# A change to a kernel

A Trainium2 kernel in raw Bass. Each change is traced through the code before it is run; then its result is given, and at the end why.

## The inputs

From the reference program:

~~~python
D_MODEL = 1024
BATCH = 1
SEQ = 512
DEPTH = 1
HEAD_DIM = 64
BRANCH_W = D_MODEL // 4
N_BRANCH = 4
N_HEADS = BRANCH_W // HEAD_DIM
SC_K = 3
SB_BLOCK = 128
SSM_GROUPS = 2
SSM_STATE = 64
SSM_CONV_K = 4
SSM_CHUNK = 256
SSM_CONV_DIM = BRANCH_W + 2 * SSM_GROUPS * SSM_STATE
MOBA_BLOCK = 256
MOBA_TOPK = 3
MOBA_QCHUNK = 128
SEQ_MULTIPLE = 256
FFN_HIDDEN = ((8 * D_MODEL + 3 * 256 - 1) // (3 * 256)) * 256
RMS_EPS = 1e-6
W_A_IN = 3 * BRANCH_W
W_B_IN = 3 * BRANCH_W
W_C_IN = BRANCH_W + SSM_CONV_DIM + N_HEADS
W_D_IN = 3 * BRANCH_W
W_G_IN = N_BRANCH * D_MODEL
IN_SPLITS = [W_A_IN, W_A_IN + W_B_IN, W_A_IN + W_B_IN + W_C_IN,
             W_A_IN + W_B_IN + W_C_IN + W_D_IN]
N_IN = W_A_IN + W_B_IN + W_C_IN + W_D_IN + W_G_IN
CHUNK = 64
EPS = 1e-6
ATT_HEADS = 16
ATT_KV_HEADS = 2
ATT_GROUP = ATT_HEADS // ATT_KV_HEADS
ATT_WIDTH = ATT_HEADS * HEAD_DIM
KV_WIDTH = ATT_KV_HEADS * HEAD_DIM
WINDOW = 128
WINDOW_CHUNKS = WINDOW // CHUNK
ROPE_THETA = 500000.0
def setup_inputs(seed=0):
    out = dict(first_inputs(seed))
    for name, value in second_inputs(seed + 1).items():
        if name != "x":
            out[name + "_2"] = value
    return out
def setup_inputs(seed=0):
    import zlib
    import numpy as np
    out = dict(_drawn_inputs(seed))
    spreads = {}
    factors = {'ssm_conv_b': 4.486,
     'ssm_norm_g': 6.155,
     'norm2_g': 4.616,
     'final_g': 2.75,
     'norm_g_2': 3.039,
     'b_merge_2': 24.563,
     'att_sinks_2': 64.0,
     'sg_b_2': 2.889,
     'sg_ln_g_2': 8.0,
     'sg_ln_b_2': 28.96}
    for name, (base, spread) in spreads.items():
        noise = np.random.default_rng([zlib.crc32(name.encode()), seed]).standard_normal(out[name].shape)
        drawn = base * np.exp(spread * noise) if base else spread * noise
        out[name] = __import__('jax').numpy.asarray(drawn.astype(out[name].dtype))
    for name, factor in factors.items():
        out[name] = (out[name] * factor).astype(out[name].dtype)
    return out
~~~

## The kernel

This version passes the check below. Parts that the changes do not touch are left out, as marked.

~~~python
import numpy as np
import concourse.bass as bass
from concourse import mybir
from contextlib import ExitStack
SEQ, DM = 512, 1024
P = 128
KD = DM // P
TT = SEQ // P
HEADS, DH = 4, 64
BW = HEADS * DH
FFN = 2816
FT = FFN // P
# ... lines 13 to 28 left out
for _n, _w in (("g1", 8), ("ca", 6), ("cw", 16), ("cb", 4), ("ng", 2), ("dsk", 2), ("g2", 8), ("fg", 8),
               ("ng2", 8), ("bm", 16), ("fg2", 8), ("sink", 16), ("dtb", 4), ("alog", 4),
# ... lines 31 to 40 left out
def build_program(nc, x, par, cst1, cst2a, w_in, w_branch, w_o, w_gu, w_down, w_in2, sg_w, sg_b, ln_g,
# ... lines 42 to 46 left out
    ctx = ExitStack()
    with ctx:
        base = (nc.sbuf_base + 31) // 32 * 32
        def place(name, shape, kb, dt=f32):
            return nc.alloc_sbuf_tensor_at(name, shape, dt, offset=base + int(kb * KB))
        sems = {}
        def sem(name):
            if name not in sems:
                sems[name] = ctx.enter_context(nc.semaphore(name))
            return sems[name]
# ... lines 57 to 69 left out
        Z0 = 116.0
# ... lines 71 to 112 left out
        msq = place("msq", [P, 2, SEQ], Z0 + 28)
        mrs = place("mrs", [P, 2, SEQ], Z0 + 24)
        acc0 = place("acc0", [P, SEQ], Z0)
        sq0 = place("sq0", [P, 2, SEQ], Z0 + 2)
        ah = place("ah", [P, 8, SEQ], Z0, f32r)
        al = place("al", [P, 8, SEQ], Z0 + 16, f32r)
        fg_t = place("fg_t", [P, 2, SEQ], Z0 + 64)
        fu_t = place("fu_t", [P, 2, SEQ], Z0 + 68)
        acc1 = place("acc1", [P, SEQ], Z0 + 32)
        acc2 = place("acc2", [P, SEQ], Z0 + 34)
        sq1 = place("sq1", [P, 2, SEQ], Z0 + 36)
        sq2 = place("sq2", [P, 2, SEQ], Z0 + 40)
        r1 = place("r1", [P, SEQ], Z0 + 44)
        r2 = place("r2", [P, SEQ], Z0 + 46)
        cs2 = place("cs2", [P, 2, SEQ], 48)
        lng = place("lng", [P, DM], 52)
        lnb = place("lnb", [P, DM], 56)
        ath = place("ath", [P, KD, SEQ], Z0, f32r)
        atl = place("atl", [P, KD, SEQ], Z0 + 16, f32r)
        sgh = place("sgh", [P, KD, SEQ], Z0, f32r)
        sgl = place("sgl", [P, KD, SEQ], Z0 + 16, f32r)
        vg = place("vg", [P, TT, DM], Z0 + 32)
# ... lines 135 to 140 stand in the diff
        za = place("za", [P, 4, SEQ], Z0 + 56)
        za_last = place("za_last", [P, 2, SEQ], Z0 + 28)
        k2 = place("k2", [P, 2, SEQ], Z0 + 64)
        v2 = place("v2", [P, TT, GW], Z0 + 68)
        wp = place("wp", [P, 3, 2, 256], Z0 + 70)
        wpt = place("wpt", [P, 2, SEQ], Z0 + 76)
        att_t = place("att_t", [P, SEQ], Z0 + 80)
        g2t = place("g2t", [P, 2, SEQ], Z0 + 64)
        ub = place("ub", [P, 2, SEQ], Z0 + 64)
        zb = place("zb", [P, 2, SEQ], Z0 + 68)
        sgt = place("sgt", [P, 2, SEQ], Z0 + 72)
        y2h = place("y2h", [P, KD, SEQ], Z0 + 32, f32r)
        y2l = place("y2l", [P, KD, SEQ], Z0 + 64, f32r)
        D0 = Z0 + 82.25
        bsb = place("bsb", [P, 8, P], D0 + 1.5)
        wT = place("wT", [P, 8, P], D0 + 5.5)
        sgw = place("sgw", [P, 8, P], Z0 + 70)
        g4t = place("g4t", [P, 2, SEQ], D0 + 1.5)
        acc3 = place("acc3", [P, SEQ], Z0)
        sq3 = place("sq3", [P, 2, SEQ], Z0 + 2)
        fo = place("fo", [P, 2, SEQ], Z0 + 8)
        ot = place("ot", [P, TT, DM], Z0 + 16)
# ... lines 163 to 173 left out
        def pcol(name, i, n=1):
            return prm[:, PAR[name][0] + i:PAR[name][0] + i + n]
        ss = sml[:, 0:4]
        rcol = sml[:, 4:8]
        dtv = sml[:, 8:24]
        dta = sml[:, 24:40]
        dts = sml[:, 40:56]
        dts2 = sml[:, 56:72]
        dtq = sml[:, 72:88]
        adt = sml[:, 88:104]
        acs = sml[:, 104:120]
        ealog = sml[:, 120:124]
        fgng = sml[:, 124:132]
        mmx = sml[:, 132:136]
        mnm = sml[:, 136:140]
        mls = sml[:, 140:144]
        mrl = sml[:, 144:148]
        wmx = sml[:, 148:154]
        wnm = sml[:, 154:160]
        wls = sml[:, 160:166]
        wes = sml[:, 166:172]
        bns = sml[:, 172:220]
        mv = sml[:, 220:228]
        lrs = sml[:, 228:232]
# ... lines 198 to 215 stand in the diff
            return za[:, m % 4, :] if m < 6 else za_last[:, m - 6, :]
        def as_f32(ap):
            return ap.bitcast(f32)
        def outer(row):
            return row.rearrange("p (c q) -> p c q", q=P)[:, 0::3, :]
        def halves(bank, row):
            return (outer(row), outer(bank[0:64, :])), (row[:, P:3 * P], bank[64:P, P:3 * P])
        def head_rows(h):
            return slice(64 * (h % 2), 64 * (h % 2) + 64)
        def array_halves(h, q, k):
            own, other = head_rows(h), head_rows(h + 1)
            return (q[own, h // 2, :], k[own, h // 2, :]), (qs[other, h // 2, :], ks[other, h // 2, :])
        def cols(w, c0, n, k0=0, k=KD):
            return w[k0 * P:(k0 + k) * P, bass.ds(c0, n)].rearrange("(k p) c -> p k c", p=P)
        N_A = 12
        ORDER = (0, 2, 3, 1)
        N_B = 16
        n_b0, n_c0 = N_A, N_A + N_B
        n_d0 = n_c0 + 4
        ffn_units = []
        _n, _h = n_d0, 0
        for part in FFN_PARTS:
            ffn_units.append((_n, part, _h))
            _n += part + 4
            _h += part
        n_e0 = _n
        n_qz = n_e0 + 1
        n_vs = n_qz + 8
        n_ga = n_vs + 4
        n_uz = n_ga + 8
        n_gs = n_uz + 8
        n_o2 = n_gs + 8
        N_UNITS = n_o2 + 4
        def tiles_before(n):
# ... lines 250 to 258 stand in the diff
            return 16 * sum(dmas(m) for m in range(n % 2, n + 1, 2))
        block = ctx.enter_context(nc.Block())
        @block.sync
        def _(sp):
            def load_x(q):
                sp.dma_start(xtm[:, :, q * 256:(q + 1) * 256],
                             x[:, q * 256:(q + 1) * 256].rearrange("(t p) c -> p t c", p=P)).then_inc(sem(f"x_in{q}"), 16)
            def load(n, src, dst=None):
                sp.dma_start(raw[:, n % 2] if dst is None else dst, src).then_inc(sem(f"raw_in{n % 2}"), 16)
            def slot_free(n):
                if n >= 2:
                    sp.wait_ge(sem("lo_done"), 2 * (n - 1))
            a_cols = (IN_XA, IN_BG, IN_CG, IN_X, IN_BC, IN_Z, IN_QD, IN_KD, IN_VD, IN_QB, IN_KB, IN_VB)
            sp.dma_start(ident, cst1[:, 0:P]).then_inc(sem("ident_in"), 16)
            load_x(0)
            sp.dma_start(raw[:, 0, :, 0:P], cols(w_in, IN_XA, P)).then_inc(sem("first_raw"), 16)
            for q in range(1, 4):
                load_x(q)
            load(0, cols(w_in, IN_XA + P, P), raw[:, 0, :, P:])
            for n, c in enumerate(a_cols):
                if n >= 1:
                    slot_free(n)
                    load(n, cols(w_in, c, UC))
                if n == 1:
                    sp.dma_start(c1[:, P:], cst1[:, P:]).then_inc(sem("c1_in"), 16)
                    sp.dma_start(wdt_in[:, :, :], cols(w_in, IN_DT, HEADS)).then_inc(sem("wdt_in"), 16)
            def stream(n0, count, sources):
                with sp.Fori(0, count // 2) as i:
                    for j in range(2):
                        u, slot = 2 * i + j, (n0 + j) % 2
                        parts = sources(u, slot)
                        for src, _ in parts:
                            sp.lower_val(src.offset * 4)
                        sp.wait_ge(sem("lo_done"), 2 * u + 2 * (n0 - 1))
                        for src, dst in parts:
                            sp.dma_start(dst, src).then_inc(sem(f"raw_in{slot}"), 16)
# ... lines 295 to 298 left out
            def swap_rows(q, k):
                for half, whole in ((qs, q), (ks, k)):
                    for to in (0, 64):
                        sp.dma_start(half[to:to + 64, :, :], whole[64 - to:P - to, :, :]).then_inc(sem("swapped"), 16)
            for q, br in enumerate(ORDER[:2]):
                for u in range(4):
# ... lines 305 to 308 left out
                    if n == n_b0 + 1:
                        sp.wait_ge(sem("yc_lo"), 2)
                        sp.wait_ge(sem("tile_free"), tiles_before(8))
                        swap_rows(qd, kd)
                    if n == n_b0 + 5:
                        sp.wait_ge(sem("mo_s"), HEADS)
                        sp.wait_ge(sem("tile_free"), tiles_before(11))
# ... lines 316 to 319 left out
            sp.wait_ge(sem("tile_done"), tiles_before(n_c0))
            sp.dma_start(cs2[:, :, :], cst2a.rearrange("p (a s) -> p a s", a=2)).then_inc(sem("c2_in"), 16)
            sp.dma_start(lng[:, :], ln_g.partition_broadcast(P)).then_inc(sem("c2_in"), 16)
            sp.dma_start(lnb[:, :], ln_b.partition_broadcast(P)).then_inc(sem("c2_in"), 16)
            sp.wait_ge(sem("m_lo"), KD)
            sp.dma_start(bsb[:, :, :].rearrange("p g i -> p (g i)"), sg_b.partition_broadcast(P)).then_inc(sem("c2_in"), 16)
# ... lines 326 to 329 left out
                stream(n0 + part, 4, both(tiles_of(w_down, 0, h0, half), tiles_of(w_down, 0, h0 + half, part - half, raw, half)))
            slot_free(n_e0)
            for k in (0, 4):
                load(n_e0, cols(w_in2, I2_K, UC, k, 4), raw[:, n_e0 % 2, k:k + 4])
            sp.wait_ge(sem("tile_done"), tiles_before(n_e0))
            sp.dma_start(sgw[:, :, :], sg_w.rearrange("g i j -> i g j")).then_inc(sem("sgw_in"), 16)
            def stream_pairs(n0, first, second):
                with sp.Fori(0, 4) as p:
                    for j, (w, c0) in enumerate((first, second)):
                        slot = (n0 + j) % 2
                        src = cols(w, p * UC + c0, UC)
                        sp.lower_val(src.offset * 4)
                        sp.wait_ge(sem("lo_done"), 4 * p + 2 * (n0 + j - 1))
                        sp.dma_start(raw[:, slot], src).then_inc(sem(f"raw_in{slot}"), 16)
            def swap_rotary(p):
                sp.wait_ge(sem("tile_free"), tiles_before(n_qz + 2 * p) + 2)
                for r in (0, 64):
                    for a, b in ((0, 8), (8, 0)):
                        sp.dma_start(rope_t[r + a:r + a + 8, :, :], rope_s[r + b:r + b + 8, :, :]).then_inc(sem("rope_in"), 16)
            for p in range(4):
                for j, c0 in enumerate((I2_Q, I2_ZA)):
                    n = n_qz + 2 * p + j
# ... lines 352 to 365 stand in the diff
            swap_rotary(3)
            for u in range(1, 4):
                slot_free(n_vs + u)
                load(n_vs + u, cols(w_in2, I2_VS + u * UC, UC))
            stream_pairs(n_ga, (w_in2, I2_GA), (w_ao, 0))
            stream_pairs(n_uz, (w_in2, I2_U), (w_in2, I2_ZS))
            stream_pairs(n_gs, (w_in2, I2_GS), (w_so, 0))
            stream(n_o2, 4, both(tiles_of(w_o2, 0)))
            for half in range(2):
                for c in range(2):
                    for t in (2 * half, 2 * half + 1):
                        sp.wait_ge(sem("out_act" if t % 2 else "out_dve"), 2 * half + c + 1)
                        sp.dma_start(out[t * P:(t + 1) * P, c * 512:(c + 1) * 512], ot[:, t, c * 512:(c + 1) * 512])\
                            .then_inc(sem("o_out"), 16)
            sp.wait_ge(sem("o_out"), 128)
        @block.gpsimd
        def _(pool):
            def rest(n, s, with_b=False):
                pool.wait_ge(sem("hi_done"), n + 1)
                if with_b:
                    a = lambda t: t[:, s].rearrange("p k c -> p (k c)")
                    nc.gpsimd.tensor_tensor(a(wlo_b), a(raw_b), as_f32(a(whi_b)), ALU.subtract)
# ... lines 388 to 426 left out
        def _(pe):
            mm = nc.tensor.matmul
            def gemm_fm(T, n, s, xh, xl, kts, col, first, whi_=whi, wlo_=wlo, hooks=None, ready=None):
                bank = bank_of(T) if isinstance(T, int) else G[T[1]]
                Tv = T if isinstance(T, int) else T[0]
                if not isinstance(T, int) or T >= 4:
                    pe.wait_ge(sem("tile_free"), free_before(T) if isinstance(T, int) else Tv - 3)
# ... lines 434 to 454 left out
                pe.wait_ge(sem("tile_free"), free_before(T))
# ... lines 456 to 480 left out
                    pe.wait_ge(sem("tile_free"), free_before(tiles_before(n) + j))
# ... lines 482 to 500 left out
            def turn_in(m):
                pe.wait_ge(sem(f"x_in{m // 2}"), 16)
                for t in range(TT):
                    last = nc.tensor.transpose((G + M)[m][:, t * P:(t + 1) * P], xtm[:, t, m * P:(m + 1) * P], ident)
                last.then_inc(sem("xT_ps"), 1)
            def first_tile():
                bank = G[0]
# ... lines 508 to 597 left out
                    pe.wait_ge(sem("tile_free"), tiles_before(9))
# ... lines 599 to 616 left out
            def attend(bank, v, probs, h, done):
                for n, (a, w) in enumerate(REG):
                    vals = v[:, n, h * DH:(h + 1) * DH]
# ... lines 620 to 634 left out
                    pe.wait_ge(sem("tile_free"), tiles_before(12))
# ... lines 636 to 720 left out
            unit_last_k(n_e0, hh, hl, KD, ("h_lo", 2 * KD), sum_both, 1)
            def turn_rows():
# ... lines 723 to 729 left out
                last.then_inc(sem("wT_ps"), 1)
            def turn_keys():
                pe.wait_ge(sem("rcol_read"), 1)
                pe.wait_ge(sem("tile_free"), tiles_before(n_e0) + 2)
# ... lines 734 to 739 left out
            def w_scores(s):
# ... lines 741 to 743 left out
                if s == 0:
                    pe.wait_ge(sem("k_ready"), 1)
                if s == 1:
                    pe.wait_ge(sem("tile_free"), tiles_before(n_qz + 2))
                if s >= 2:
                    pe.wait_ge(sem("w_p"), s - 1)
                kv = m // 4
                for i in range(2):
# ... lines 752 to 754 left out
                    for h in range(2):
                        r = slice(64 * h, 64 * h + 64)
                        last = mm(w_bank(s)[64 * i:64 * i + 64, h, lo:192], q2[r, m % 4, n * 64:n * 64 + 64],
                                  k2[r, kv, k0 * 64:n * 64 + 64], start=True, stop=True)
                last.then_inc(sem("w_ps"), 1)
            def w_turn(s):
# ... lines 761 to 764 left out
                for h in range(2):
                    for kb_ in keys_of(c):
                        last = nc.tensor.transpose(M[2][:, (2 * h + kb_) * P:(2 * h + kb_ + 1) * P],
                                                   wp[:, s % 3, h, kb_ * P:(kb_ + 1) * P], ident)
                last.then_inc(sem("w_t"), 1)
            def w_values(s):
# ... lines 771 to 774 left out
                kv = m // 4
                for h in range(2):
                    for kb_ in keys_of(c):
                        last = mm(M[3][64 * h:64 * h + 64, c * P:(c + 1) * P], v2[:, c - 1 + kb_, kv * DH:(kv + 1) * DH],
# ... lines 779 to 793 left out
            for p in range(4):
                n = n_qz + 2 * p
# ... lines 796 to 811 left out
            unit_fm(n_ga, hooks={4: w_slot})
            unit_last_k(n_ga + 1, ath, atl, KD, ("at_lo", 0))
            pairs_after_first(n_ga, ath, atl)
            for p in range(4):
                unit_fm(n_uz + 2 * p)
                if p == 0:
                    pe.wait_ge(sem("vb_ready"), TT)
                    pe.wait_ge(sem("wT_copied"), 2)
                for j in range(2):
# ... lines 821 to 823 left out
                    for t in range(TT):
                        last = mm(M[m % 2][:, t * P:(t + 1) * P], vg[:, t, m * P:(m + 1) * P], wT[:, m, :],
# ... lines 826 to 838 left out
            def last_tile(m, half):
                T, n = LAST + 2 * half + m - 6, N_UNITS - 1
                o = G[T % 4][:, 0:HALF]
                tok, col = slice(half * HALF, (half + 1) * HALF), (m - 6) * P
                pe.wait_ge(sem("tile_free"), T - 3)
# ... lines 844 to 890 left out
        def _(act):
# ... lines 892 to 904 left out
            def link(ins):
                links[0] += 1
                ins.then_inc(sem("act_link"), 1)
                act.wait_ge(sem("act_link"), links[0])
            def rsqrt(dst, mean_of, n):
                link(fn(dst, mean_of, ACT.Ln, scale=1.0 / n, bias=pcol("eps", 0)))
# ... lines 911 to 916 left out
            for m in range(KD):
# ... lines 918 to 921 left out
                fn(hh[:, m, :], (G + M)[m][:, :], ACT.Copy, scale=pcol("g1", m)).then_inc(sem("h_hi"), 1)
# ... lines 923 to 934 left out
            fn(ealog, pcol("alog", 0, 4), ACT.Exp).then_inc(sem("ealog"), 1)
# ... lines 936 to 1023 left out
                            act.wait_ge(sem("tile_free"), tiles_before(5) + i - 3)
# ... lines 1025 to 1041 left out
                    act.wait_ge(sem("tile_free"), tiles_before(n) + 2 * j + 1)
# ... lines 1043 to 1048 left out
            for p in range(4):
                for j in range(2):
# ... lines 1051 to 1053 left out
                    act.wait_ge(sem("tile_free"), tiles_before(n_c0) + m + 1)
                    if m >= 2:
                        act.wait_ge(sem("acc0"), m - 1)
                    fn(hh[:, m, :], xT[:, m, :], ACT.Copy, scale=pcol("g2", m)).then_inc(sem("h_hi"), 1)
# ... lines 1058 to 1061 left out
            for f, (n0, part, h0) in enumerate(ffn_units):
# ... lines 1063 to 1066 left out
                        act.wait_ge(sem("tile_free"), 4 * i + tiles_before(n) + 1)
                        fn(fg_t[:, n % 2, :], fg_t[:, n % 2, :], ACT.Silu).then_inc(sem("gate_act"), 1)
                if f < len(FFN_PARTS) - 1:
                    with act.Fori(0, 2) as i:
                        for j in range(2):
                            split(n0 + part + j + 1, i)
                    continue
                for m in range(KD):
                    n = n0 + part + m // 2
                    if m % 2 == 0:
                        split(n + 1)
                    act.wait_ge(sem("tile_free"), tiles_before(n) + m % 2 + 1)
                    if m >= 2:
                        act.wait_ge(sem("acc2"), m - 1)
                    fn(hh[:, m, :], xT[:, m, :], ACT.Copy, scale=fgng[:, m:m + 1]).then_inc(sem("h_hi"), 1)
                    fn(sq1[:, m % 2, :], xT[:, m, :], ACT.Square)
                    fn(sq2[:, m % 2, :], xT[:, m, :], ACT.Square, scale=pcol("fg", m)).then_inc(sem("sq12"), 1)
            split(n_e0 + 1)
            act.preload_act_table_set(EXP_LN)
            act.wait_ge(sem("norm_ps"), 2)
            link(fn(r1[:, :], M[0][:, :], ACT.Ln, scale=1.0 / DM, bias=pcol("eps", 0)))
            fn(r2[:, :], r1[:, :], ACT.Exp, scale=-1.0).then_inc(sem("rms12"), 1)
            act.wait_ge(sem("rms12"), 1)
            fn(r1[:, :], r1[:, :], ACT.Exp, scale=-0.5).then_inc(sem("rms12"), 1)
# ... lines 1091 to 1096 stand in the diff
                b, m = 2 * (s % 3), s // TT
                for h in range(2):
                    p = w_bank(s)[:, h, w_from(s):]
                    fn(p, p, ACT.Exp, bias=wnm[:, b + h:b + h + 1], accum_out=wls[:, b + h:b + h + 1])
                for h in range(2):
                    last = fn(w_cols(s, 1)[:, h:h + 1], pcol("sink", 2 * m + h), ACT.Exp, bias=wnm[:, b + h:b + h + 1])
                last.then_inc(sem("w_e"), 1)
            def w_turned(s):
                act.wait_ge(sem("w_t"), s + 1)
                if s >= 2:
                    act.wait_ge(sem("w_v"), s - 1)
                if s % TT == 0:
                    for h in range(2):
                        last = fn(wpt[:, s % 2, (2 * h + 1) * P:(2 * h + 2) * P], M[2][:, (2 * h + 1) * P:(2 * h + 2) * P], ACT.Copy)
                else:
                    last = fn(wpt[:, s % 2, :], M[2][:, :], ACT.Copy)
                last.then_inc(sem("w_pt"), 1)
            def w_out(m):
                act.wait_ge(sem("w_o"), m + 1)
                fn(ath[:, m, :], att_t[:, :], ACT.Copy).then_inc(sem("at_hi"), 1)
            def w_slot():
                i = pos[0]
# ... lines 1119 to 1127 left out
            def attention_gate(m):
                act.wait_ge(sem("tile_free"), tiles_before(n_qz + m // 2 * 2 + 1) + m % 2 + 1)
# ... lines 1130 to 1132 left out
            for p in range(4):
                n = n_qz + 2 * p
# ... lines 1135 to 1150 left out
            split(n_ga + 1)
# ... lines 1152 to 1154 left out
                act.wait_ge(sem("tile_free"), tiles_before(n_vs + 4))
# ... lines 1156 to 1158 left out
            def gates(n0, buf, i0, bias0):
                for p in range(4):
                    for u in range(2):
                        if n0 != n_ga or p + u > 0:
                            split(n0 + 2 * p + u + 1)
                        if u == 0:
                            for j in range(2):
                                m = 2 * p + j
                                act.wait_ge(sem("tile_free"), tiles_before(n0 + 2 * p) + j + 1)
                                fn(buf[:, j, :], buf[:, j, :], ACT.Sigmoid, bias=pcol("bm", bias0 + m)).then_inc(sem("gm_act"), 1)
# ... lines 1169 to 1173 left out
            gates(n_ga, g2t, 0, 0)
# ... lines 1175 to 1178 left out
                    act.wait_ge(sem("tile_free"), tiles_before(n) + j + 1)
# ... lines 1180 to 1182 left out
                    act.wait_ge(sem("tile_free"), tiles_before(n + 1) + j + 1)
# ... lines 1184 to 1191 left out
                act.wait_ge(sem("tile_free"), count)
# ... lines 1193 to 1228 left out
        def _(dve):
            v = nc.vector
            tt, ts, stt = v.tensor_tensor, v.tensor_scalar, v.scalar_tensor_tensor
            links = [0]
            def link(ins):
                links[0] += 1
                ins.then_inc(sem("dve_link"), 1)
                dve.wait_ge(sem("dve_link"), links[0])
            def tile_ready(T):
                dve.wait_ge(sem("tile_done"), T + 1)
            def scaled(T, dst, scale=None):
                tile_ready(T)
                if scale is None:
                    ins = tt(dst, bank_of(T)[:, :], R[:, :], ALU.mult)
                else:
                    ins = stt(out=dst, in0=bank_of(T)[:, :], scalar=scale, in1=R[:, :], op0=ALU.mult, op1=ALU.mult)
                ins.then_inc(sem("tile_free"), 1)
                dve.wait_ge(sem("tile_free"), T + 1)
            def scaled_tm(T, dsts, w):
                tile_ready(T)
                for i, (t, dst) in enumerate(dsts):
                    last = ts(dst, G[T % 4][:, i * w:(i + 1) * w], rcol[:, t:t + 1], None, ALU.mult)
                last.then_inc(sem("tile_free"), 1)
# ... lines 1252 to 1254 left out
            for m in range(KD):
                dve.wait_ge(sem("h_hi"), m + 1)
                stt(out=hl[:, m, :], in0=(G + M)[m][:, :], scalar=pcol("g1", m), in1=as_f32(hh[:, m, :]),
                    op0=ALU.mult, op1=ALU.subtract).then_inc(sem("h_lo"), 1)
                for g in {0: (0,), 1: (1,), KD - 1: (2, 3)}.get(m, ()):
                    v.tensor_copy(xT[:, g, :], G[g][:, :]).then_inc(sem("xg_kept"), 1)
            ts(half_c, pcol("cw", 0, 20), 0.5, None, ALU.mult)
            tt(fgng, pcol("fg", 0, 8), pcol("ng2", 0, 8), ALU.mult)
            dve.wait_ge(sem("rcol"), 1)
            for t in range(TT):
                last = ts(xbuf[:, t, 0:P], ident, rcol[:, t:t + 1], None, ALU.mult)
# ... lines 1266 to 1271 left out
            v.tensor_reduce(one_of_32, ident.rearrange("p (g c) -> p c g", g=4)[:, 0:HEADS, :], AX.X, ALU.add)
            dve.wait_ge(sem("wdt_in"), 16)
            tt(wdt[:, :, 0:HEADS], wdt_in[:, :, :], pcol("g1", 0, KD).unsqueeze(2).broadcast_to((P, KD, HEADS)), ALU.mult)\
                .then_inc(sem("wdt"), 1)
            def conv_a(f):
                link(tt(cbuf[:, f, 2:], cbuf[:, f, 2:], xa[:, f, :], ALU.mult))
                link(ts(xa[:, f, :], cbuf[:, f, 0:SEQ], pcol("ca", f), None, ALU.mult))
                for k in (1, 2):
                    link(stt(out=xa[:, f, :], in0=cbuf[:, f, k:k + SEQ], scalar=pcol("ca", 2 * k + f), in1=xa[:, f, :],
                             op0=ALU.mult, op1=ALU.add))
                tt(xa[:, f, :], xa[:, f, :], bgate[:, f, :], ALU.mult).then_inc(sem("ya"), 1)
            def silu_out(i, dst, val):
                dve.wait_ge(sem("sig"), i + 1)
                stt(out=dst, in0=etmp[:, :], scalar=1.0, in1=val, op0=ALU.add, op1=ALU.mult).then_inc(sem("silu"), 1)
            conv_dst = [xs[:, 0, :], xs[:, 1, :], bm[:, :], cm[:, :]]
            def conv_c(f):
                d = conv_dst[f]
                link(ts(d, xbuf[:, f, 0:SEQ], half_c[:, f:f + 1], half_c[:, 16 + f:17 + f], ALU.mult, ALU.add))
                for k in (1, 2, 3):
                    last = stt(out=d, in0=xbuf[:, f, k:k + SEQ], scalar=half_c[:, 4 * k + f:4 * k + f + 1], in1=d, op0=ALU.mult, op1=ALU.add)
# ... lines 1292 to 1297 left out
            def st_dtT():
                dve.wait_ge(sem("dtT_ps"), 1)
                for t in range(TT):
                    a = slice(t * HEADS, (t + 1) * HEADS)
                    last = tt(dtv[:, a], M[0][:, a], pcol("dtb", 0, 4), ALU.add)
                last.then_inc(sem("dt_f"), 1)
                dve.wait_ge(sem("dt_f"), 2)
                link(ts(dts, dtv, -1.0, None, ALU.mult))
                tt(dta, dtv, dts, ALU.max).then_inc(sem("dt_abs"), 1)
                dve.wait_ge(sem("dt_exp"), 1)
                link(ts(dts, dta, 2.0, None, ALU.add))
# ... lines 1309 to 1311 left out
                link(ts(dtq, dts2, 1.0 / 17, None, ALU.mult))
                for d in (15, 13, 11, 9, 7, 5, 3):
                    link(stt(out=dtq, in0=dtq, scalar=1.0 / d, in1=dts2, op0=ALU.add, op1=ALU.mult))
                link(stt(out=dtq, in0=dtq, scalar=1.0, in1=dts, op0=ALU.add, op1=ALU.mult))
                link(ts(dtv, dtv, 0.0, None, ALU.max))
                link(stt(out=dtv, in0=dtq, scalar=2.0, in1=dtv, op0=ALU.mult, op1=ALU.add))
                dve.wait_ge(sem("ealog"), 1)
                stt(out=adt.rearrange("p (t h) -> p t h", h=HEADS), in0=dtv.rearrange("p (t h) -> p t h", h=HEADS), scalar=-1.0,
# ... lines 1320 to 1328 left out
            def st_xsT():
                for b in range(2):
                    dve.wait_ge(sem("xsT_ps"), b + 1)
                    for i in range(2):
                        t = 2 * b + i
                        d = dtv[:, t * HEADS:(t + 1) * HEADS].unsqueeze(2).broadcast_to((P, HEADS, DH))
# ... lines 1335 to 1346 left out
            def st_mh1(h):
# ... lines 1348 to 1352 left out
                for n, (a, w) in enumerate(REG):
                    last = ts(dec[:, a:a + w], M[3][:, n * P:SEQ], acs[:, n * HEADS + h:n * HEADS + h + 1], 0.0,
# ... lines 1355 to 1361 left out
            def st_mh2(h):
# ... lines 1363 to 1365 left out
                for part, acc in halves(M[0], xs[r, f, :]):
                    last = stt(out=part, in0=part, scalar=prm[r, PAR["dsk"][0] + f:PAR["dsk"][0] + f + 1], in1=acc, op0=ALU.mult, op1=ALU.add)
# ... lines 1368 to 1372 left out
            def st_mn(g):
                dve.wait_ge(sem("yrstd"), g + 1)
                stt(out=sz[:, g, :], in0=sz[:, g, :], scalar=pcol("ng", g), in1=mrs[:, g, :], op0=ALU.mult, op1=ALU.mult)\
# ... lines 1376 to 1378 left out
            def st_mo1(h):
                dve.wait_ge(sem("mo_s"), h + 1)
                for c in range(TT):
                    b, o = QBANK[c]
                    diag = M[b][:, o + c * P:o + (c + 1) * P]
                    last = tt(diag, diag, negmask, ALU.add)
# ... lines 1385 to 1391 left out
                ts(mnm, mmx, -1.0, None, ALU.mult).then_inc(sem("mo_nm"), 1)
                dve.wait_ge(sem("mo_e"), h + 1)
                link(v.reciprocal(mrl, mls))
                for c in range(TT):
                    a, w = QREG[c]
                    last = ts(mp[:, a:a + w], mp[:, a:a + w], mrl[:, c:c + 1], None, ALU.mult)
# ... lines 1398 to 1407 left out
            def st_st1(h):
                dve.wait_ge(sem("st_ln"), h + 1)
                for b, c, a, w in RUNS:
                    last = stt(out=stsp[:, a:a + w], in0=M[b][:, c:c + w], scalar=0.0, in1=stl[:, a:a + w], op0=ALU.max, op1=ALU.add)
# ... lines 1412 to 1415 left out
                for b, c, a, w in RUNS:
                    stt(out=stl[:, a:a + w], in0=M[b][:, c:c + w], scalar=0.0, in1=stl[:, a:a + w], op0=ALU.min, op1=ALU.subtract)
# ... lines 1418 to 1434 left out
            for n in range(N_A):
                for j in range(2):
# ... lines 1437 to 1455 left out
                    elif n in (6, 9):
                        scaled(T, (qd if n == 6 else qb)[:, j, :], DH ** -0.5)
# ... lines 1458 to 1467 left out
            for i in range(N_B):
                n, br = n_b0 + i, i // 4
                for j in range(2):
                    t, T = 2 * i + j, tiles_before(n_b0 + i) + 2 * j
                    m, g = t % KD, gt[:, t % 2, :]
                    tile_ready(T)
                    tt(g, G[T % 4][:, :], R[:, :], ALU.mult).then_inc(sem("tile_free"), 1)
                    dve.wait_ge(sem("gate"), t + 1)
                    tile_ready(T + 1)
                    if br == 0:
                        stt(out=merged[:, m, :], in0=g, scalar=1.0, in1=G[(T + 1) % 4][:, :], op0=ALU.add, op1=ALU.mult)\
                            .then_inc(sem("tile_free"), 1)
                    else:
                        stt(out=g, in0=g, scalar=1.0, in1=G[(T + 1) % 4][:, :], op0=ALU.add, op1=ALU.mult)\
                            .then_inc(sem("tile_free"), 1)
                        dve.wait_ge(sem("tile_free"), T + 2)
                        last = tt(merged[:, m, :], merged[:, m, :], g, ALU.add)
                        if br == 3:
                            last.then_inc(sem("m_sum"), 1)
                            for mm_ in ([m - 1] if m else []) + ([m] if m == KD - 1 else []):
                                dve.wait_ge(sem("m_hi"), mm_ + 1)
                                stt(out=ml[:, mm_, :], in0=merged[:, mm_, :], scalar=0.5, in1=as_f32(mh[:, mm_, :]),
# ... lines 1490 to 1493 left out
            def accumulate(acc, sq, m, name):
                if m == 0:
                    v.tensor_copy(acc[:, :], sq[:, 0, :]).then_inc(sem(name), 1)
                else:
                    dve.wait_ge(sem(name), m)
                    tt(acc[:, :], acc[:, :], sq[:, m % 2, :], ALU.add).then_inc(sem(name), 1)
            def add_residual(T, m):
                tile_ready(T)
                tt(xT[:, m, :], xT[:, m, :], G[T % 4][:, :], ALU.add).then_inc(sem("tile_free"), 1)
            for m in range(KD):
                add_residual(tiles_before(n_c0) + m, m)
                dve.wait_ge(sem("h_hi"), KD + m + 1)
                stt(out=hl[:, m, :], in0=xT[:, m, :], scalar=pcol("g2", m), in1=as_f32(hh[:, m, :]),
# ... lines 1507 to 1510 left out
            def hidden_pair(i, n0, h0, before):
                for j in range(2):
# ... lines 1513 to 1516 left out
                    tt(fg_t[:, s, :], G[T % 4][:, :], R[:, :], ALU.mult).then_inc(sem("tile_free"), 1)
                    dve.wait_ge(sem("tile_done"), 4 * i + T + 2)
                    tt(fu_t[:, s, :], G[(T + 1) % 4][:, :], R[:, :], ALU.mult).then_inc(sem("tile_free"), 1)
                    dve.wait_ge(sem("tile_free"), 4 * i + T + 2)
# ... lines 1521 to 1523 left out
                    ts(flat(ah), fu_t[:, s, :], 1.0, None, ALU.mult).then_inc(sem("dve_link"), 1)
                    dve.wait_ge(sem("dve_link"), 4 * i + before + 2 * j + 2)
                    tt(flat(al), fu_t[:, s, :], as_f32(flat(ah)), ALU.subtract).then_inc(sem("act_lo"), 1)
            for f, (n0, part, h0) in enumerate(ffn_units):
                with dve.Fori(0, part // 2) as i:
                    hidden_pair(i, n0, h0, links[0])
                links[0] += 2 * part
                T0 = tiles_before(n0 + part)
                if f < len(FFN_PARTS) - 1:
                    with dve.Fori(0, 2) as i:
                        for q in range(4):
                            tile = xT[:, bass.ds(4 * i + q, 1), :].rearrange("p a s -> p (a s)")
                            dve.wait_ge(sem("tile_done"), 4 * i + T0 + q + 1)
                            tt(tile, tile, G[(T0 + q) % 4][:, :], ALU.add).then_inc(sem("tile_free"), 1)
                    dve.wait_ge(sem("tile_free"), T0 + KD)
                    continue
                for m in range(KD):
                    add_residual(T0 + m, m)
                    dve.wait_ge(sem("h_hi"), 2 * KD + m + 1)
                    stt(out=hl[:, m, :], in0=xT[:, m, :], scalar=fgng[:, m:m + 1], in1=as_f32(hh[:, m, :]),
                        op0=ALU.mult, op1=ALU.subtract).then_inc(sem("h_lo"), 1)
                    dve.wait_ge(sem("sq12"), m + 1)
# ... lines 1546 to 1551 stand in the diff
            dve.wait_ge(sem("rms12"), 3)
            tt(R[:, :], r1[:, :], r2[:, :], ALU.mult).then_inc(sem("R3"), 1)
            T = tiles_before(n_e0)
            dve.wait_ge(sem("c2_in"), 64)
            tile_ready(T)
            dve.wait_ge(sem("R3"), 1)
# ... lines 1558 to 1564 stand in the diff
                    last = stt(out=k2[64 * half:64 * half + 64, kv, :], in0=G[T % 4][r, :], scalar=DH ** -0.5, in1=cs2[r, 0, :],
                               op0=ALU.mult, op1=ALU.mult)
            last.then_inc(sem("tile_free"), 1)
            tile_ready(T + 1)
# ... lines 1569 to 1587 stand in the diff
                dve.wait_ge(sem("k_ready"), 1)
            pos = [0]
            def w_soft(s):
                b, m = 2 * (s % 3), s // TT
                dve.wait_ge(sem("w_ps"), s + 1)
                if s % TT == 0:
                    link(v.memset(w_bank(s)[0:64, :, 64:P], NEG))
                link(v.reduce_max(w_cols(s, 0), w_bank(s)[:, :, w_from(s):], AX.X))
                stt(out=wnm[:, b:b + 2], in0=w_cols(s, 0), scalar=-1.0, in1=less_sink[:, 2 * m:2 * m + 2],
                    op0=ALU.mult, op1=ALU.min).then_inc(sem("w_nm"), 1)
            def w_norm(s):
                b, sl, lo = 2 * (s % 3), s % 3, w_from(s)
                dve.wait_ge(sem("w_e"), s + 1)
                link(tt(w_cols(s, 2), w_cols(s, 1), wls[:, b:b + 2], ALU.add))
                link(v.reciprocal(wls[:, b:b + 2], w_cols(s, 2)))
                if s >= 3:
                    dve.wait_ge(sem("w_t"), s - 2)
                for i in range(2):
                    r = slice(64 * i, 64 * i + 64)
                    last = tt(wp[r, sl, :, 64 * i + lo:64 * i + 192], w_bank(s)[r, :, lo:],
                              wls[r, b:b + 2].unsqueeze(2).broadcast_to((64, 2, 192 - lo)), ALU.mult)
                last.then_inc(sem("w_p"), 1)
# ... lines 1610 to 1621 left out
                if between:
                    between()
                if i % 2 == 0:
                    for s in (i, i + 1):
                        if s < STEPS:
                            w_norm(s)
                if i % TT == 3 and i >= 7:
                    w_out((i - 7) // TT)
                if i % TT == 0 and i >= 8:
                    w_rest((i - 8) // TT)
                pos[0] += 1
            def gate_attention(p):
                for m in (2 * p, 2 * p + 1):
                    dve.wait_ge(sem("za_e"), m + 1)
                    stt(out=za_tile(m), in0=za_e[:, m % 2, :], scalar=1.0, in1=za_tile(m), op0=ALU.add, op1=ALU.mult)\
                        .then_inc(sem("za"), 1)
                dve.wait_ge(sem("za"), 2 * p + 2)
            for p in range(4):
                n = n_qz + 2 * p
                def take_q(j):
                    T = tiles_before(n) + j
                    tile_ready(T)
# ... lines 1644 to 1650 stand in the diff
                def take_za(j):
                    m, T = 2 * p + j, tiles_before(n + 1) + j
                    tile_ready(T)
                    if 4 <= m < 6:
                        dve.wait_ge(sem("w_o"), m - 3)
                    scaled(T, za_tile(m), 0.5)
                def scale_x(j):
                    m = 2 * p + j
# ... lines 1659 to 1672 stand in the diff
                w_slot()
                w_slot(lambda: take_q(1))
                gate_attention(p - 1)
                finish_q()
                w_slot()
                take_za(0)
                w_slot(lambda: scale_x(0))
                w_slot()
                take_za(1)
                scale_x(1)
            dve.wait_ge(sem("x_scaled"), KD)
            for p in range(4):
                n = n_vs + p
                for j in range(2):
                    T = tiles_before(n) + j
                    w_slot()
                    tile_ready(T)
                    for i in range(2):
                        t = (T % 2) * 2 + i
                        last = ts(vg[:, t, p * UC:(p + 1) * UC], bank_of(T)[:, i * UC:(i + 1) * UC], rcol[:, t:t + 1], None, ALU.mult)
                    last.then_inc(sem("tile_free"), 1)
                    dve.wait_ge(sem("tile_free"), T + 1)
# ... lines 1695 to 1699 left out
            def layer_norm_stats():
# ... lines 1701 to 1708 left out
                link(ts(lrs, mv.rearrange("p (t a) -> p t a", a=2)[:, :, 1], EPS, None, ALU.add))
                v.reciprocal(lrs, lrs).then_inc(sem("ln_var"), 1)
                dve.wait_ge(sem("ln_rs"), 1)
            def layer_norm(t):
                link(ts(vg[:, t, :], vg[:, t, :], mv[:, 2 * t:2 * t + 1], lrs[:, t:t + 1], ALU.subtract, ALU.mult))
                link(tt(vg[:, t, :], vg[:, t, :], lng[:, :], ALU.mult))
                tt(vg[:, t, :], vg[:, t, :], lnb[:, :], ALU.add).then_inc(sem("vb_ready"), 1)
            def gates(n0, buf, second):
                for p in range(4):
# ... lines 1718 to 1724 left out
                    for j in range(2):
                        m, T = 2 * p + j, tiles_before(n + 1) + j
                        dve.wait_ge(sem("gm_act"), m + 1 + (KD if second else 0))
                        tile_ready(T)
                        if not second:
                            tt(y2[:, m, :], G[T % 4][:, :], buf[:, j, :], ALU.mult).then_inc(sem("tile_free"), 1)
                            dve.wait_ge(sem("tile_free"), T + 1)
                        else:
                            tt(buf[:, j, :], G[T % 4][:, :], buf[:, j, :], ALU.mult).then_inc(sem("tile_free"), 1)
                            dve.wait_ge(sem("tile_free"), T + 1)
                            tt(y2[:, m, :], y2[:, m, :], buf[:, j, :], ALU.add).then_inc(sem("y2_sum"), 1)
                            dve.wait_ge(sem("y2_hi"), m + 1)
                            tt(y2l[:, m, :], y2[:, m, :], as_f32(y2h[:, m, :]), ALU.subtract).then_inc(sem("y2_lo"), 1)
            gates(n_ga, g2t, False)
            for p in range(4):
# ... lines 1740 to 1744 left out
                for j in range(2):
# ... lines 1746 to 1748 left out
                    ins = tt(d.rearrange("p (t i) -> p t i", t=TT), M[m % 2][:, :].rearrange("p (t i) -> p t i", t=TT),
                             bsb[:, m, :].unsqueeze(1).broadcast_to((P, TT, P)), ALU.add)
# ... lines 1751 to 1759 left out
            def last_sum(T, m, tok):
                width = tok.stop - tok.start
                tile_ready(T)
                tt(xT[:, m, tok], xT[:, m, tok], G[T % 4][:, 0:width], ALU.add).then_inc(sem("tile_free"), 1)
                dve.wait_ge(sem("tile_free"), T + 1)
                if m >= 2:
                    dve.wait_ge(sem("o_ps"), m - 1)
                ts(fo[:, m % 2, tok], xT[:, m, tok], pcol("fg2", m), None, ALU.mult).then_inc(sem("fo"), 1)
            def rows_out(t):
                for c in (0, 512):
                    o = ot[:, t, c:c + 512]
                    ts(o, o, rcol[:, t:t + 1], None, ALU.mult).then_inc(sem("out_dve"), 1)
# ... lines 1772 to 1775 left out
            for half in range(2):
# ... lines 1777 to 1780 left out
                tt(acc3[:, tok], acc3[:, tok], sq3[:, 0, tok], ALU.add).then_inc(sem("acc3"), 1)
# ... lines 1782 to 1813 left out
        np.repeat(np.asarray(ssm_d).reshape(2, 2).T, 64, axis=0), col(norm2_g), col(final_g), col(norm_g_2), col(b_merge_2),
        col(final_g_2), row(att_sinks_2), row(ssm_dt_bias), row(ssm_a_log),
        np.full((P, 1), EPS, np.float32)], axis=1))
# ... lines 1817 to 1831 left out
~~~

## The check

Each version is built for the chip and then run in the instruction-level simulator with its race detector on. The run must end, and the outputs must be finite and agree with the reference within bounds. A version can fail by a data race, a semaphore race, a deadlock, NaN or inf, wrong values, a read of memory that it has not written, or a refusal by the build. The simulator fills memory that was never written with NaN and refuses most reads of bytes that still belong to an earlier tile.

## Change 1, to the kernel above

~~~diff
--- before.py
+++ after.py
@@ -135,6 +135,8 @@
         rope_q = place("rope_q", [P, 2, SEQ], Z0 + 32)
         rope_t = place("rope_t", [P, 2, SEQ], Z0 + 36)
         rope_s = place("rope_s", [P, 2, SEQ], Z0 + 40)
+        key_s = place("key_s", [P, SEQ], Z0 + 80)
+        key_t = place("key_t", [P, 2, SEQ], Z0 + 28)
         za_e = place("za_e", [P, 2, SEQ], Z0 + 12)
         y2 = place("y2", [P, KD, SEQ], Z0 + 48)
         q2 = place("q2", [P, 4, SEQ], Z0 + 48)
@@ -198,18 +200,17 @@
         half_c = sml[:, 232:252]
         less_sink = sml[:, 132:148]
         one_of_32 = sml[:, 252:256]
-        G = [ctx.enter_context(nc.psum_tensor(f"gemm{i}", [P, 512], f32)) for i in range(2)]
-        gemm23 = ctx.enter_context(nc.psum_tensor("gemm23", [P, 1024], f32))
-        G = G + [gemm23[:, 0:512], gemm23[:, 512:1024]]
+        gemm01 = ctx.enter_context(nc.psum_tensor("gemm01", [P, 1024], f32))
+        G = [gemm01[:, 0:512], gemm01[:, 512:1024]] + [ctx.enter_context(nc.psum_tensor(f"gemm{i}", [P, 512], f32)) for i in (2, 3)]
         mix01 = ctx.enter_context(nc.psum_tensor("mix01", [P, 1024], f32))
         M = [mix01[:, 0:512], mix01[:, 512:1024]] + [ctx.enter_context(nc.psum_tensor(f"mix{i}", [P, 512], f32)) for i in (2, 3)]
         STEPS = KD * TT
         W_AT = ((12,), (4, 20), (12,), (4, 20))
         W_END = STEPS + 5
         def w_bank(s):
-            return (mix01, gemm23)[s % 2][:, :].rearrange("p (h c) -> p h c", h=2)[:, :, 0:192]
+            return (mix01, gemm01)[s % 2][:, :].rearrange("p (h c) -> p h c", h=2)[:, :, 0:192]
         def w_cols(s, i):
-            return (mix01, gemm23)[s % 2][:, 448 + 4 * i:448 + 4 * i + 2]
+            return (mix01, gemm01)[s % 2][:, 448 + 4 * i:448 + 4 * i + 2]
         def w_from(s):
             return 64 if s % TT == 0 else 0
         def za_tile(m):
@@ -250,9 +251,9 @@
             return 2 * n + 2 * min(max(n - n_b0, 0), N_B)
         LAST, HALF = tiles_before(N_UNITS - 1), SEQ // 2
         def bank_of(T):
-            return G[T % 2] if tiles_before(n_qz + 2) <= T < tiles_before(n_ga + 1) else G[T % 4]
+            return G[2 + T % 2] if tiles_before(n_qz + 2) <= T < tiles_before(n_ga + 1) else G[T % 4]
         def free_before(T):
-            return T - 1 if tiles_before(n_qz + 2) <= T < tiles_before(n_ga + 2) else T - 3
+            return T - 1 if tiles_before(n_qz + 3) <= T < tiles_before(n_ga + 1) else T - 3
         def raw_count(n):
             def dmas(m):
                 return 2 if n_b0 <= m < n_c0 or n_d0 <= m <= n_e0 else 1
@@ -352,14 +353,11 @@
                     slot_free(n)
                     load(n, cols(w_in2, c0 + p * UC, UC))
                     if p == 0 and j == 1:
-                        sp.wait_ge(sem("tile_free"), tiles_before(n_e0) + 1)
-                        for r in (0, 64):
-                            for a, b in ((0, 8), (8, 0)):
-                                for kv in range(2):
-                                    sp.dma_start(rope_t[r + a:r + a + 8, kv, :], rope_s[64 * kv + b:64 * kv + b + 8, 0, :])\
-                                        .then_inc(sem("rope_in"), 16)
+                        sp.wait_ge(sem("key_s"), 1)
+                        for a, b in ((0, 8), (8, 0)):
+                            for kv in range(2):
+                                sp.dma_start(key_t[a:a + 8, kv, :], key_s[64 * kv + b:64 * kv + b + 8, :]).then_inc(sem("key_in"), 16)
                     if p >= 1 and j == 0:
-                        sp.wait_ge(sem("k_ready"), 1)
                         swap_rotary(p - 1)
             slot_free(n_vs)
             load(n_vs, cols(w_in2, I2_VS, UC))
@@ -1091,6 +1089,10 @@
             act.wait_ge(sem("n3_var"), 1)
             rsqrt(r2[:, :], r2[:, :], DM).then_inc(sem("rms12"), 1)
             act.preload_act_table_set(EXP_TANH)
+            act.wait_ge(sem("key_s"), 1)
+            for a, b in ((0, 8), (8, 0)):
+                for kv in range(2):
+                    act.dma_start(key_t[64 + a:72 + a, kv, :], key_s[64 * kv + b:64 * kv + b + 8, :]).then_inc(sem("key_in"), 16)
             pos = [0]
             def w_exp(s):
                 act.wait_ge(sem("w_nm"), s + 1)
@@ -1546,6 +1548,7 @@
                     accumulate(acc1, sq1, m, "acc1")
                     accumulate(acc2, sq2, m, "acc2")
             dve.wait_ge(sem("acc1"), KD)
+            v.memset(key_t[:, :, :], 0.0)
             link(v.memset(rope_t[:, :, :], 0.0))
             dve.wait_ge(sem("rms12"), 1)
             tt(r2[:, :], M[1][:, :], r2[:, :], ALU.mult).then_inc(sem("n3_var"), 1)
@@ -1558,7 +1561,8 @@
             for i in range(2):
                 last = tt(cs2[:, i, :], cs2[:, i, :], R[:, :], ALU.mult)
             link(last)
-            stt(out=rope_s[:, 0, :], in0=G[T % 4][:, :], scalar=DH ** -0.5, in1=cs2[:, 1, :], op0=ALU.mult, op1=ALU.mult)
+            stt(out=key_s[:, :], in0=G[T % 4][:, :], scalar=DH ** -0.5, in1=cs2[:, 1, :], op0=ALU.mult, op1=ALU.mult)\
+                .then_inc(sem("key_s"), 1)
             for kv in range(2):
                 for half in range(2):
                     r = slice(64 * kv, 64 * kv + 64)
@@ -1569,19 +1573,21 @@
             tt(wpt[:, 0, :], G[(T + 1) % 4][:, :], R[:, :], ALU.mult).then_inc(sem("tile_free"), 1)
             dve.wait_ge(sem("rcol_ps"), 1)
             v.tensor_copy(rcol, M[2][:, :].rearrange("p (t c) -> p t c", t=TT)[:, :, 0]).then_inc(sem("rcol_read"), 1)
-            dve.wait_ge(sem("wT_ps"), 1)
-            for b in range(2):
-                last = v.tensor_copy(wT[:, 4 * b:4 * b + 4, :].rearrange("p g i -> p (g i)"), M[b][:, :])
-            last.then_inc(sem("wT_copied"), 1)
-            dve.wait_ge(sem("wT_copied"), 1)
-            v.memset(wT[64:P, :, 0:64], 0.0).then_inc(sem("wT_copied"), 1)
-            v.memset(wp[0:64, :, :, 192:256], 0.0)
-            v.memset(wp[64:P, :, :, 0:64], 0.0)
-            link(ts(less_sink, pcol("sink", 0, 16), -1.0, None, ALU.mult))
+            def mixing_weights():
+                dve.wait_ge(sem("wT_ps"), 1)
+                for b in range(2):
+                    last = v.tensor_copy(wT[:, 4 * b:4 * b + 4, :].rearrange("p g i -> p (g i)"), M[b][:, :])
+                last.then_inc(sem("wT_copied"), 1)
+                dve.wait_ge(sem("wT_copied"), 1)
+                v.memset(wT[64:P, :, 0:64], 0.0).then_inc(sem("wT_copied"), 1)
+            def attention_consts():
+                v.memset(wp[0:64, :, :, 192:256], 0.0)
+                v.memset(wp[64:P, :, :, 0:64], 0.0)
+                link(ts(less_sink, pcol("sink", 0, 16), -1.0, None, ALU.mult))
             def finish_keys():
-                dve.wait_ge(sem("rope_in"), 128)
+                dve.wait_ge(sem("key_in"), 128)
                 dve.wait_ge(sem("tile_free"), tiles_before(n_e0) + 1)
-                tt(k2[:, :, :], k2[:, :, :], rope_t[:, :, :], ALU.add)
+                tt(k2[:, :, :], k2[:, :, :], key_t[:, :, :], ALU.add)
                 dve.wait_ge(sem("v2_ps"), 1)
                 last = v.tensor_copy(v2[:, :, :].rearrange("p t c -> p (t c)"), M[2][:, :])
                 last.then_inc(sem("k_ready"), 1)
@@ -1644,7 +1650,7 @@
                     tt(rope_s[:, j, :], bank_of(T)[:, :], cs2[:, 1, :], ALU.mult)
                     tt(rope_q[:, j, :], bank_of(T)[:, :], cs2[:, 0, :], ALU.mult).then_inc(sem("tile_free"), 1)
                 def finish_q():
-                    dve.wait_ge(sem("rope_in"), 128 + 64 * (p + 1))
+                    dve.wait_ge(sem("rope_in"), 64 * (p + 1))
                     b = 2 * p % 4
                     tt(q2[:, b:b + 2, :], rope_q[:, :, :], rope_t[:, :, :], ALU.add).then_inc(sem("q_ready"), 1)
                     dve.wait_ge(sem("q_ready"), p + 1)
@@ -1659,14 +1665,16 @@
                     stt(out=xT[:, m, :], in0=xT[:, m, :], scalar=pcol("fg", m), in1=r1[:, :], op0=ALU.mult, op1=ALU.mult)\
                         .then_inc(sem("x_scaled"), 1)
                 if p == 0:
-                    tile_ready(tiles_before(n))
+                    take_q(0)
+                    mixing_weights()
+                    take_q(1)
                     finish_keys()
-                    take_q(0)
-                    take_q(1)
+                    attention_consts()
+                    take_za(0)
                     finish_q()
-                    for j in range(2):
-                        take_za(j)
-                        scale_x(j)
+                    scale_x(0)
+                    take_za(1)
+                    scale_x(1)
                     continue
                 w_slot()
                 take_q(0)
~~~

### Trace

1. The hunks in order.
- Placement: key_s is 2 KiB at Z0+80, key_t is 4 KiB at Z0+28.
- PSUM: gemm01 becomes the paired tensor, G[2] and G[3] become single banks; odd-step `w_bank` and `w_cols` move to gemm01.
- `bank_of` gives G[2 + T % 2]; the T-1 range of `free_before` becomes n_qz+3 up to n_ga+1.
- SP: four key DMAs into key_t on key_in after key_s; the k_ready wait before `swap_rotary` goes.
- ACT: four more key DMAs for rows 64 and up.
- DVE: memset of key_t; key product goes to key_s; wT copy and constants become functions; finish_keys reads key_t; finish_q waits 64*(p+1); the p == 0 order changes.

2. Key_s bytes: Z0+80 to Z0+82 lie under `att_t`, and D0 starts at Z0+82.25. att_t belongs to attention outputs, which follow `k_ready`; that increment follows `dve.wait_ge(sem("key_in"), 128)`, so all eight reads of key_s have landed. FFN buffers fg_t and fu_t end at Z0+72. Some earlier placements are left out.

3. Key_t bytes: Z0+28 to Z0+32 overlap msq, the last two rows of al, atl and sgl, and za_last. Could PE still read al when the memset runs? The memset follows the loop whose last trip is `add_residual(T0 + 7, 7)`, with `tile_ready` on the last down-projection tile. MATMULs complete in program order, so every al read is over. za_last is first written at p=3 and atl at at_lo, both behind k_ready. No clash there.

4. Is the memset complete before the DMAs write key_t? It has no increment of its own. The DMAs wait for `key_s`, raised by a much later DVE instruction behind link(memset rope_t) and link(last). The Trainium skill's Vector page says the next DVE op does not start until the pipe empties, unless it is not held; its warning concerns a read just behind a write. Here the semaphore wait of link(memset rope_t) stands between, so the zeros are in place.

5. Key rotation values. Old r=0 and r=64 gave eight DMAs into rope_t. SP now does key_t[a:a+8], ACT key_t[64+a:72+a], with source 64*kv+b: the same map, remaining rows zero. Increments: 4*16 on SP plus 4*16 on ACT = 128, and the one wait is for 128. No partial count is tested, so the two queues cannot mislead it. Both are HWDGE issuers, legal for an SBUF copy.

6. Can ACT's new wait on key_s hang? key_s needs c2_in 64 from SP, tile n_e0 from PE, and R3, which needs rms12 = 3. ACT issues increments 1, 2 and 3 and `split(n_e0 + 1)` before the wait; n_e0's h_lo and sq12 precursors are earlier too. SP's key_s wait follows the loads of n_qz and n_qz+1, whose `slot_free` needs units up to n_e0. No cycle.

7. Tile numbers. tiles_before(n) = 2n+32 here. n_e0 = 32+22+4L for L FFN parts, so tiles_before(n_e0) = 140+8L, 0 mod 4. n_e0 uses G0,G1; n_qz G2,G3; n_qz+1 G0,G1; n_qz+2 is in range and uses G2,G3, as does n_qz+3.

8. Is T-3 enough for n_qz+2? G2's former user is tile T-4 of n_qz, and tile_free >= T-3 means tiles through T-4 are freed. n_qz+3 reuses G2 from T-2 and waits T-1. A middle unit, n_vs+1, has the same two-bank distance and T-1. n_ga (2 mod 4, G2,G3) is the last in range, T-1. n_ga+2 uses G2 from n_ga at T-4, with T-3. The numbers agree.

9. First gemm01 scores: `if s == 1` waits tile_free tiles_before(n_qz + 2), meaning za tiles on G0,G1 of n_qz+1 are evacuated. Exactly what the moved bank needs.

10. Last gemm01 scores against n_ga+1, now first back on G0. Its wait T-3 names only tiles, not scores. The printed call `unit_last_k(n_ga + 1, ath, atl, KD, ("at_lo", 0))` carries no hook, and its final k needs the last attention output, so every PE slot must precede it in PE order, the turn of step 31 included. That turn reads wp written by w_norm(31), whose instructions also read gemm01; the wait on w_p lies in omitted lines, though w_turn cannot be correct without it. w_exp is before w_norm by `w_e`. Ordered.

11. New DVE order at p=0: take_q(0), mixing_weights, take_q(1), finish_keys, attention_consts, take_za(0), finish_q, scale_x(0), take_za(1), scale_x(1). Does PE need k_ready or q_ready before the n_qz tiles or the first za tile? W_AT gives 1+2+1+2 = 6 slots per pair, and DVE prints six `w_slot` calls for p >= 1 and none for p=0. The hooks for p=0 are omitted, but that match puts scores after n_qz+1. PE's printed wT_copied wait is at n_uz. turn_keys needs rcol_read and tile_free of n_e0, both before take_q(0).

12. Waits that moved with the blocks. w_scores(0) writes mix01, from which wT is copied: k_ready follows mixing_weights, which waits wT_copied. wp at Z0+70 overlaps sgw: its memsets now follow the wT_ps wait still, so the sgw reads are finished. less_sink is linked before any w_soft.

13. Rope buffers: take_q(0) may overwrite rope_s at once, because keys no longer use it. swap_rotary(0) waits tiles_before(n_qz)+2, after both take_q; its four DMAs give 64. p=3 gives 256 = 64*4. swap_rotary(p) writes rope_t only after take_q(1) of p, which follows finish_q(p-1) with its q_ready wait. Dropping SP's k_ready is harmless since finish_keys no longer reads rope_t.

14. Legality: the key_s product has one PSUM input and one SBUF input; key_t and k2 both start at partition 0. Eight PSUM banks in total as before. G slices as access patterns are already the form of M[0].

15. No fault is found. The riskiest access is n_ga+1 writing G0 after the step-31 scores, closed by PE order through `("at_lo", 0)`; the omitted p=0 hooks and early placements leave some doubt. The forecast is a pass.

Verdict before the run: it passes the check (chance of passing: 84 in 100).

### Result

The version passed the check. It also gave the right result on a Trainium2 chip.

## Why change 1 passed

A near version failed with a semaphore race:

~~~text
SemaphoreRace: SP (I-634) increments semaphore 120:rope_in from 128 to 144 and is not ordered after DVE (I-9799)'s wait for it >= 128, which can be met by SP (I-627) (incremented it to 16), Activation (I-7954) (incremented it to 32), SP (I-628) (incremented it to 48), Activation (I-7955) (incremented it to 64), SP (I-629) (incremented it to 80), Activation (I-7956) (incremented it to 96), SP (I-630) (incremented it to 112), Activation (I-7957) (incremented it to 128) and also by Activation (I-7954) (incremented it to 32), SP (I-628) (incremented it to 48), Activation (I-7955) (incremented it to 64), SP (I-629) (incremented it to 80), Activation (I-7956) (incremented it to 96), SP (I-630) (in [cut]
~~~

From that version to this one:

~~~diff
--- before.py
+++ after.py
@@ -357,5 +357,5 @@
                         for a, b in ((0, 8), (8, 0)):
                             for kv in range(2):
-                                sp.dma_start(key_t[a:a + 8, kv, :], key_s[64 * kv + b:64 * kv + b + 8, :]).then_inc(sem("rope_in"), 16)
+                                sp.dma_start(key_t[a:a + 8, kv, :], key_s[64 * kv + b:64 * kv + b + 8, :]).then_inc(sem("key_in"), 16)
                     if p >= 1 and j == 0:
                         swap_rotary(p - 1)
@@ -1093,5 +1093,5 @@
             for a, b in ((0, 8), (8, 0)):
                 for kv in range(2):
-                    act.dma_start(key_t[64 + a:72 + a, kv, :], key_s[64 * kv + b:64 * kv + b + 8, :]).then_inc(sem("rope_in"), 16)
+                    act.dma_start(key_t[64 + a:72 + a, kv, :], key_s[64 * kv + b:64 * kv + b + 8, :]).then_inc(sem("key_in"), 16)
             pos = [0]
             def w_exp(s):
@@ -1586,5 +1586,5 @@
                 link(ts(less_sink, pcol("sink", 0, 16), -1.0, None, ALU.mult))
             def finish_keys():
-                dve.wait_ge(sem("rope_in"), 128)
+                dve.wait_ge(sem("key_in"), 128)
                 dve.wait_ge(sem("tile_free"), tiles_before(n_e0) + 1)
                 tt(k2[:, :, :], k2[:, :, :], key_t[:, :, :], ALU.add)
@@ -1651,5 +1651,5 @@
                     tt(rope_q[:, j, :], bank_of(T)[:, :], cs2[:, 0, :], ALU.mult).then_inc(sem("tile_free"), 1)
                 def finish_q():
-                    dve.wait_ge(sem("rope_in"), 128 + 64 * (p + 1))
+                    dve.wait_ge(sem("rope_in"), 64 * (p + 1))
                     b = 2 * p % 4
                     tt(q2[:, b:b + 2, :], rope_q[:, :, :], rope_t[:, :, :], ALU.add).then_inc(sem("q_ready"), 1)
~~~

The easiest place to break was the counting in `finish_keys`. SP used to wait on `k_ready` before `swap_rotary(p - 1)`, which put the query swaps' increments after the key wait. That wait is gone. `swap_rotary(0)` now waits only for `tiles_before(n_qz + 2 * p) + 2`, met once `take_q(1)` is done, and `take_q(1)` stands before `finish_keys()`.

What holds it is the separate semaphore: four key DMAs on SP and four on ACT raise `key_in` by 16 each, 128 in all, the whole of what `dve.wait_ge(sem("key_in"), 128)` counts. `rope_in` then carries only swaps, and `swap_rotary(1)` follows the wait of `finish_q(0)` through `tile_free`.

The near version put all of them on `rope_in`. The message lists SP I-627 to I-630 and Activation I-7954 to I-7957 reaching 128, then SP I-634 going to 144, unordered after the DVE wait for 128; I-634 is likely the first DMA of `swap_rotary(0)`. A swap's 16 could replace a key DMA's, so `key_t` could be read early. The rule comes from the message, and the Trainium skill's DMA page gives the same hazard for in-flight DMAs sharing a semaphore. The near version on a chip: not run.

The trace in hindsight. The forecast was right. Step 5 decided it, counting 64 + 64 = 128 on `key_in`, but it did not ask what sharing `rope_in` would do.

Step 13 is false in its reason: "Dropping SP's k_ready is harmless since finish_keys no longer reads rope_t". In the near version `finish_keys` reads `key_t` as well, and the race appeared; the old wait also ordered the increments, and the new `key_in` replaces that.

Recounted and sound: 140+8L, the T-3 and T-1 waits, six slots, 64*(p+1) up to 256. Steps 10 and 11 rested on left-out lines (the `w_p` wait, the p = 0 hooks), and step 2 on unseen placements; the pass settles these for the checker, and the chip run gave the right result.

To carry over. When a change drops a wait that kept later DMAs behind an earlier count, check whether those DMAs raise the semaphore being counted; a separate semaphore for each group keeps the full count unambiguous.
